# A change to a kernel

A Trainium2 kernel in raw Bass. Each change is traced through the code before it is run; then its result is given, and at the end why.

## The inputs

From the reference program:

~~~python
D_MODEL = 1024
BATCH = 1
SEQ = 256
DEPTH = 2
GRID_W = 64
CTX_LEN = 256
CHUNK = 64
SHORT_CONV = 3
GLA_HEADS = 4
GLA_DK = 128
GLA_DV = 256
GLA_GATE_RANK = 16
GLA_GATE_TAU = 16.0
SSD_HEADS = 16
SSD_HEADDIM = 64
SSD_STATE = 128
SSD_GROUPS = 2
DT_MIN = 0.001
DT_MAX = 0.1
CONF_CH = D_MODEL
CONF_KERNEL = 31
GDN_HEADS = 8
GDN_DK = 128
GDN_DV = 128
N_EXPERTS = 16
EC_CAPACITY = 2
EXPERT_FF = D_MODEL
GLA_QK = GLA_HEADS * GLA_DK
GLA_V = GLA_HEADS * GLA_DV
SSD_INNER = SSD_HEADS * SSD_HEADDIM
SSD_BC = SSD_GROUPS * SSD_STATE
GDN_QK = GDN_HEADS * GDN_DK
GDN_V = GDN_HEADS * GDN_DV
AB_SPLITS = (GLA_QK, GLA_QK, GLA_V, GLA_V, 2 * GLA_GATE_RANK, SSD_INNER, SSD_INNER, SSD_BC, SSD_BC, 2 * SSD_HEADS)
IN_AB = 2 * GLA_QK + 2 * GLA_V + 2 * GLA_GATE_RANK + 2 * SSD_INNER + 2 * SSD_BC + 2 * SSD_HEADS
AB_MIX = GLA_V + SSD_INNER
CD_SPLITS = (CONF_CH, CONF_CH, GDN_QK, GDN_QK, GDN_V, GDN_V, 2 * GDN_HEADS, 2 * GDN_HEADS)
CD_MIX = CONF_CH + GDN_V
~~~

The reference program's inputs, by name, type and shape:

~~~text
x: float32 [1, 256, 1024]
c: float32 [1, 1024]
ctx: float32 [1, 256, 1024]
c_ctx: float32 [1024]
mod_w: float32 [2, 1024, 6144]
mod_b: float32 [2, 6144]
norm1_g: float32 [2, 1024]
norm2_g: float32 [2, 1024]
ab_w_in: float32 [1, 1024, 5696]
ab_b_in: float32 [1, 5696]
ab_w_out: float32 [1, 2048, 1024]
ab_b_out: float32 [1, 1024]
gla_w_gate2: float32 [1, 2, 16, 512]
gla_b_gate2: float32 [1, 2, 512]
gla_norm_g: float32 [1, 1024]
ssd_conv_w: float32 [1, 3, 1536]
ssd_conv_b: float32 [1, 1536]
ssd_dt_bias: float32 [1, 2, 16]
ssd_a_log: float32 [1, 2, 16]
ssd_d: float32 [1, 16]
ssd_norm_g: float32 [1, 1024]
cd_w_in: float32 [1, 1024, 6176]
cd_b_in: float32 [1, 6176]
cd_w_out: float32 [1, 2048, 1024]
cd_b_out: float32 [1, 1024]
conf_dw_w: float32 [1, 31, 1024]
conf_dw_b: float32 [1, 1024]
conf_ln_g: float32 [1, 1024]
conf_ln_b: float32 [1, 1024]
gdn_conv_w: float32 [1, 3, 3072]
gdn_a_log: float32 [1, 2, 8]
gdn_dt_bias: float32 [1, 2, 8]
gdn_norm_g: float32 [1, 1024]
moe_router: float32 [2, 1024, 16]
moe_w1: float32 [2, 16, 1024, 1024]
moe_w3: float32 [2, 16, 1024, 1024]
moe_w2: float32 [2, 16, 1024, 1024]
final_norm_g: float32 [1024]
~~~

## The kernel

This version passes the check below. Parts that the changes do not touch are left out, as marked.

~~~python
from contextlib import ExitStack
import concourse.bass as bass
from concourse import mybir
ALU = mybir.AluOpType
ACT = mybir.ActivationFunctionType
F32 = mybir.dt.float32
I32 = mybir.dt.int32
BF16 = mybir.dt.bfloat16
AX = mybir.AxisListType
P = 128
D = 1024
KD = D // P
# ... lines 13 to 25 left out
COLS = [("mod_b0", 48), ("mod_b1", 48), ("norm1", 16), ("norm2", 16), ("final", 8), ("cvec", 16),
        ("ab_b", 45), ("ab_bout", 8), ("gla_bg", 8), ("gla_g", 8), ("ssd_cw", 36), ("ssd_cb", 12),
        ("ssd_g", 8), ("ssd_dtb", 1), ("ssd_alog", 1), ("cd_b", 49), ("cd_bout", 8), ("conf_w", 248),
        ("conf_b", 8), ("conf_g", 8), ("conf_bb", 8), ("gdn_cw", 72), ("gdn_g", 8), ("gdn_dtb", 1),
        ("gdn_alog", 1)]
COL_AT = {}
NCOLS = 0
for _name, _width in COLS:
    COL_AT[_name] = NCOLS
    NCOLS += _width
AB_GLA = [("small", 0)] + [("q", i) for i in range(4)] + [("k", i) for i in range(4)] \
    + [("v", i) for i in range(8)] + [("r", i) for i in range(8)]
AB_SSD = [("xs", i) for i in range(8)] + [("bm", 0), ("bm", 1), ("cm", 0), ("cm", 1)] + [("z", i) for i in range(8)]
# ... lines 39 to 52 stand in the diff
RING = 3
MOE_ORDER = [("w1", 0, 0), ("w1", 0, 1), ("w3", 0, 0), ("w3", 0, 1), ("w1", 1, 0), ("w1", 1, 1),
# ... lines 55 to 64 left out
def hybrid_backbone(nc, A, out):
    rg = Ring()
    with ExitStack() as ctx:
# ... lines 68 to 75 left out
        cols = sb("cols", [P, NCOLS])
        modT = sb("modT", [P, 2, 12, 4, 2])
        afac = sb("afac", [P, 2, 2, KD, 2])
# ... lines 79 to 93 left out
        def col(name, i=0, n=1):
            return cols[:, COL_AT[name] + i:COL_AT[name] + i + n]
        def mod(layer, part, k, s):
            return modT[:, layer, 2 * part + k // 4, k % 4, s:s + 1]
        with ExitStack() as st:
# ... lines 99 to 117 left out
            with ExitStack() as s2:
# ... lines 119 to 128 left out
                alog_e = sb("alog_e", [P, 1], F32, s2)
                dtc, ac, sp_w, sp_l, sp_z, sp_u = [x[:, i, :] for i in range(6)]
# ... lines 131 to 198 left out
        S = {}
        def sg(name):
            if name not in S:
                S[name] = sem(name)
            return S[name]
# ... lines 204 to 216 left out
        def load_group(sp, n, stage, i):
# ... lines 218 to 231 left out
            elif stage in ("about", "cdout"):
                w = A["ab_wo"] if stage == "about" else A["cd_wo"]
                sp.dma_start(ring[:, s, :, :], w[i:i + 4].rearrange("c p n -> p c n")).then_inc(landed[s], 16)
        GLA_KINDS = {"small": ("plain", False, True), "q": ("plain", False, True), "k": ("plain", False, True),
                     "v": ("plain", True, True), "r": ("silu", False, True)}
        SSD_KINDS = {"z": ("silu", False, True), "xs": ("conv", True, True), "bm": ("conv", True, True),
# ... lines 238 to 241 left out
        def plan(stage, tiles, kinds, bias, bias0):
            made = []
            for j, (kind, i) in enumerate(tiles):
                how, turn, both = kinds[kind]
                made.append(dict(group=rg.first[stage] + j // 8, place=j % 8, kind=kind, i=i, how=how,
                                 no=counts["tile"], last=j % 8 == 7 or j == len(tiles) - 1,
                                 turn=counts["turn"] if turn else None, conv=counts["conv"] if how == "conv" else None,
                                 c0=0 if both else SEQ, bias=col(bias, bias0 + j)))
# ... lines 250 to 252 left out
            return made
        PLAN = {"gla": plan("gla", AB_GLA, GLA_KINDS, "ab_b", 0), "ssd": plan("ssd", AB_SSD, SSD_KINDS, "ab_b", len(AB_GLA)),
# ... lines 255 to 265 left out
        conv_turn = [p["turn"] for made in PLAN.values() for p in made if p["conv"] is not None]
# ... lines 267 to 271 left out
        def _(sp):
            sp.dma_start(cols[:, :], A["cols"]).then_inc(consts_in, 16)
# ... lines 274 to 286 left out
        def _(pe):
# ... lines 288 to 290 left out
            def modulation(layer, r):
# ... lines 292 to 298 stand in the diff
                    w = slot(first + kh).rearrange("p g (k n) -> p g k n", k=4)
                    for k in range(4):
                        for g in range(4):
                            last = mm(ps[6][32 * g:32 * g + 32, :], act_c[:, 4 * kh + k, :], w[:, g, k, :],
                                      start=(kh == 0 and k == 0), stop=(kh == 1 and k == 3),
                                      tile_position=(0, 32 * g))
                    last.then_inc(w_used, 1)
                pe.drain().then_inc(sg("mod_rows"), 1)
# ... lines 307 to 314 stand in the diff
            def norm(i, cw):
# ... lines 316 to 320 left out
            def gla_gate(n):
                h, d = n // 2, n % 2
                if n == 0:
                    pe.wait_ge(consts_in, 64)
                    pe.wait_ge(sg("proj_evacuated"), 1)
# ... lines 326 to 328 left out
            def project(made, lag=2, gates=None, ready=None):
                for j in range(len(made) + lag):
                    if j < len(made):
                        p = made[j]
                        if p["place"] == 0:
                            group_in(p["group"])
                        if p["no"] >= 4:
                            pe.wait_ge(sg("proj_evacuated"), p["no"] - 3)
                        w = slot(p["group"]).rearrange("p a (b k c) -> p (a b) k c", b=2, k=KD)[:, p["place"]]
                        for k in range(KD):
                            if j == 0 and ready is not None:
                                pe.wait_ge(sg("h_ready"), ready + k + 1)
                            last = mm(ps[p["no"] % 4][:, p["c0"]:T], w[:, k, :], hT[:, k, p["c0"]:T],
                                      start=(k == 0), stop=(k == KD - 1))
                        last.then_inc(sg("proj_done"), 1)
                        if p["last"]:
                            pe.drain().then_inc(w_used, 1)
                    if gates and j % 3 == 1 and j < 24:
                        gates(j // 3)
                    if j >= lag and made[j - lag]["turn"] is not None:
                        p = made[j - lag]
                        m = p["turn"]
                        pe.wait_ge(sg("turn_ready"), m + 1)
                        if m >= 2:
                            pe.wait_ge(sg("turn_copied"), m - 1)
                        src = turn_source(p)
                        for t in range(p["c0"] // P, NT):
                            last = nc.tensor.transpose(ps[4 + m % 2][:, t * P:(t + 1) * P], src[:, t * P:(t + 1) * P], ident[:, :])
                        last.then_inc(sg("turn_done"), 1)
            def gla():
# ... lines 359 to 397 left out
                for h in range(GH):
# ... lines 399 to 404 left out
                            last = nc.tensor.transpose(ps[2 * (h % 2) + e][:, t * P:(t + 1) * P], src, ident[:, :])
# ... lines 406 to 411 stand in the diff
                mm(ps[2][:, 0:256], ones[:, :], albuf[:, :, :], start=True, stop=True).then_inc(sg("gate_cums_turned"), 1)
            def ssd():
                prime(pe, "ssd_bc")
                prime(pe, "ssd_y")
                for g in range(2):
# ... lines 417 to 422 left out
                    for d in range(2):
                        n = 2 * g + d
                        order = [0, 1, 2, 3] if d == 0 else [1, 0, 3, 2]
                        def decays(k, hp):
# ... lines 427 to 429 left out
                            mm(ps[hp][:, :].rearrange("p (t i) -> p t i", t=NT), identb[:, :], m_far[:, d:d + 1, :].broadcast_to([P, NT, P]),
# ... lines 431 to 632 left out
            def experts(layer, streams):
                first = rg.first[f"moe{layer}"]
                q0 = Q * layer
                with pe.Fori(0, Q) as q:
# ... lines 637 to 694 left out
                    for dt in range(KD):
# ... lines 696 to 700 left out
                            last = mm(ps[7 if dt % 2 else 4][:, 256 * s:256 * s + 256], yex[s][:, dt * P:(dt + 1) * P],
                                      gateT[:, s, bass.ds(q, 1), :], start=True, stop=True, skip_group_check=True)
# ... lines 703 to 723 stand in the diff
            experts(0, (0, 1))
# ... lines 725 to 731 stand in the diff
            pe.wait_ge(sg("conf_done"), 1)
            out_projection("cdout", 1, lambda k: conf[:, k, :] if k < 8 else og[:, k - 8, :], SEQ)
# ... lines 734 to 740 left out
        def _(act):
            A_ = nc.scalar.activation
            def conditioning():
                act.wait_ge(sg("cond_zeroed"), 1)
                A_(act_c[:, :, 0:2], col("cvec", 0, 16).rearrange("p (s k) -> p k s", s=2), ACT.Silu).then_inc(sg("cond_ready"), 1)
            def modulation(layer, r):
# ... lines 747 to 752 stand in the diff
                    act.wait_ge(consts_in, 48)
# ... lines 754 to 756 left out
                    A_(hT[:, k, T - cw:T], x[:, k, T - cw:T], ACT.Square).then_inc(sg("norm_squares"), 1)
# ... lines 758 to 768 stand in the diff
                        if s == 0 and cw < T:
                            continue
                        cc = slice(s * SEQ, (s + 1) * SEQ)
                        last = A_(hT[:, k, cc], hT[:, k, cc], ACT.Identity, bias=mod(layer, 3 * which, k, s),
                                  scale=afac[:, layer, which, k, s:s + 1])
                    last.then_inc(sg("h_ready"), 1)
            def gla_logits(n):
                h, d = n // 2, n % 2
                act.wait_ge(sg("gla_gz"), n + 1)
                A_(gz, ps[6 + n % 2][:, :], ACT.Identity, bias=col("gla_bg", 4 * d + h)).then_inc(sg("gla_z"), 1)
            def gla_softplus(n):
                act.wait_ge(sg("gla_absz"), n + 1)
                A_(gu, gu, ACT.Exp, scale=-1.0)
                if n:
# ... lines 783 to 789 stand in the diff
                    act.drain()
                    for t in range(NT if first == 0 else 2):
                        A_(mrow[:, t * P:t * P + P], v[:, p["i"], t, :], ACT.Square, accum_out=rkq[:, p["i"], first + t:first + t + 1])
                def finish_conv(p):
                    c = p["conv"]
                    act.wait_ge(sg("conv_done"), c + 1)
                    to = conv_sum(p)[:, p["c0"]:T] if dest(p) is None else dest(p)
                    A_(to, conv_sum(p)[:, p["c0"]:T], ACT.Silu, bias=conv_bias(p)).then_inc(sg("conv_silu"), 1)
                    if p["turn"] is not None:
                        act.drain().then_inc(sg("turn_ready"), 1)
                waiting = None
                for j, p in enumerate(made):
                    bank, c0 = ps[p["no"] % 4], p["c0"]
                    act.wait_ge(sg("proj_done"), p["no"] + 1)
                    if p["how"] == "conv":
# ... lines 805 to 810 left out
                        A_(conv_pad(p)[:, s0:2, 1:SEQ + 1], bank[:, c0:T].rearrange("p (s t) -> p s t", t=SEQ), ACT.Identity,
                           bias=p["bias"]).then_inc(sg("proj_evacuated"), 1)
                        act.drain().then_inc(sg("conv_in"), 1)
                    elif p["how"] in ("gate", "glu"):
# ... lines 815 to 817 left out
                        A_(gsig[i % 2] if p["how"] == "gate" else gval[i % 2], bank[:, SEQ:T],
                           ACT.Sigmoid if p["how"] == "gate" else ACT.Identity, bias=p["bias"]).then_inc(sg("proj_evacuated"), 1)
                        if p["how"] == "glu":
                            act.drain().then_inc(sg("glu_in"), 1)
                    elif p["turn"] is not None:
                        if p["turn"] >= 2:
                            act.wait_ge(sg("turn_done"), p["turn"] - 1)
                        A_(turn_source(p), bank[:, :], ACT.Identity, bias=p["bias"]).then_inc(sg("proj_evacuated"), 1)
                        act.drain().then_inc(sg("turn_ready"), 1)
                    else:
                        A_(dest(p), bank[:, c0:T], ACT.Silu if p["how"] == "silu" else ACT.Identity,
                           bias=p["bias"]).then_inc(sg("proj_evacuated"), 1)
                    if gates and j % 3 == 1:
                        gla_logits(j // 3)
                    if gates and j % 3 == 2:
                        gla_softplus(j // 3)
                    if waiting is not None:
                        finish_conv(waiting)
# ... lines 836 to 841 stand in the diff
                    if p["kind"] in ("k", "q") and p["turn"] is not None:
                        kq_squares(p)
            def conformer_norm():
# ... lines 845 to 851 left out
                for k in range(KD):
                    act.wait_ge(sg("conf_scaled"), k + 1)
                    A_(conf[:, k, :], conf[:, k, :], ACT.Silu, bias=col("conf_bb", k), scale=col("conf_g", k))
                act.drain().then_inc(sg("conf_done"), 1)
            def gdn_gates():
                act.wait_ge(sg("root_in"), 5)
                A_(rkq[:, :, :], rkq[:, :, :], ACT.Sqrt).then_inc(sg("root_out"), 1)
                act.wait_ge(sg("sp_abs"), 2)
                A_(gcb[64:128, :], small[64:128, :], ACT.Sigmoid)
                A_(Um[0][0:64, :], Um[0][0:64, :], ACT.Exp, scale=-1.0).then_inc(sg("sp_u"), 1)
                A_(alogx[0:64, :], cols[0:64, COL_AT["gdn_alog"]:COL_AT["gdn_alog"] + 1], ACT.Exp)
                act.wait_ge(sg("sp_w"), 2)
                A_(Xm[0][0:64, :], Ym[0][0:64, :], ACT.Ln).then_inc(sg("sp_ln"), 1)
                act.wait_ge(sg("gate_gap"), 2)
                A_(egl2, egl2, ACT.Exp)
                A_(egc, gcT, ACT.Exp)
                A_(ekd, ekd, ACT.Exp).then_inc(sg("gate_exps"), 1)
            def gdn():
                def decays(h):
                    act.wait_ge(sg("gdn_kT"), h + 1)
                    A_(kc, ps[0][:, :], ACT.Copy)
                    for d in range(2):
                        act.wait_ge(sg("gdn_bc"), 4 * h + d + 1)
                        for t in range(NT):
                            last = A_(dec[d][:, t * P:t * P + P], ps[4 - d][:, t * P:t * P + P], ACT.Exp, bias=gcT[:, t, d, bass.ds(h, 1)], scale=-1.0)
                        last.then_inc(sg("gdn_decay"), 1)
                def head(h, more):
                    act.wait_ge(sg("gdn_o"), h)
                    A_(qc, ps[1][:, 0:SEQ], ACT.Copy).then_inc(sg("gdn_kc"), 1)
                    for d in range(2):
                        act.wait_ge(sg("gdn_bc"), 4 * h + d + 3)
                        for t in range(2):
                            last = A_(aqk[d][:, t * P:t * P + P], ps[6 + d][:, t * P:t * P + P], ACT.Exp, bias=ngcT[:, 2 + t, d, bass.ds(h, 1)])
# ... lines 885 to 904 left out
            def out_projection(layer, streams):
                act.wait_ge(sg("out_bias"), layer + 1)
                for c in range(8):
# ... lines 908 to 910 left out
                    for s in streams:
                        cc = slice(s * SEQ, (s + 1) * SEQ)
                        last = A_(hT[:, c % 2, cc], ps[c % 4][:, cc], ACT.Identity, bias=gbias[:, c, s:s + 1], scale=mod(layer, 2, c, s))
                    last.then_inc(sg("out_scaled"), 1)
            def route(layer, streams):
                n = 2 * len(streams)
                for m in range(2 * n):
# ... lines 918 to 920 left out
                    if m == 1:
                        act.wait_ge(sg("logits_shifted"), layer + 1)
                        A_(aff[:, NT - n:NT, :], aff[:, NT - n:NT, :], ACT.Exp).then_inc(sg("aff_exp"), 1)
            def experts(layer, streams):
                q0 = Q * layer
                with act.Fori(0, Q) as q:
# ... lines 927 to 944 left out
                    for hd in range(2):
                        act.wait_ge(sg("moe_y"), n + hd + 1)
                        act.wait_ge(sg("moe_sum"), 8 * q + 8 * q0)
# ... lines 948 to 964 stand in the diff
                    for d in range(2):
                        n = 2 * g + d
                        with act.Fori(0, 4) as pair:
                            for hp in range(2):
# ... lines 969 to 971 left out
                                for t in range(NT):
                                    last = A_(seg[hp][:, t * P:t * P + P], ps[hp][:, t * P:t * P + P], ACT.Exp,
# ... lines 974 to 980 left out
            def gla():
                def exps(n, d):
                    g = gcum[:, bass.ds(n, 1), :].rearrange("p a c -> p (a c)")
                    act.wait_ge(sg("gla_gap"), n + 1)
                    A_(QG[d], g, ACT.Exp, scale=1.0 / 16)
                    A_(K0[d], g, ACT.Exp, scale=-1.0 / 16)
                    A_(egl[:, d, :], g.rearrange("p (c j) -> p c j", j=CH)[:, :, CH - 1 if d == 0 else 0], ACT.Exp, scale=1.0 / 16)
                    A_(K1[d], K1[d], ACT.Exp, scale=1.0 / 16).then_inc(sg("gla_exps"), 1)
# ... lines 989 to 1016 left out
            def dest(p):
# ... lines 1018 to 1024 left out
            def ssd_conv_bias(p):
                return col("ssd_cb", {"xs": 0, "bm": 8, "cm": 10}[p["kind"]] + p["i"])
            act.dma_start(dsk[:, :], A["ssd_d"].broadcast_to([P, SH])).then_inc(consts_in, 16)
            act.wait_ge(consts_in, 48)
            conditioning()
            norm(0, 0, 0, T)
# ... lines 1031 to 1054 stand in the diff
            act.wait_ge(sg("x_ready"), 3)
            act.dma_start(router[:, :, :], A["router"][1]).then_inc(sg("router_in"), 16)
# ... lines 1057 to 1061 left out
        def _(dve):
            V = nc.vector
            def modulation(layer, r):
                dve.wait_ge(sg("mod_turned"), 3 * layer + r + 1)
                src = ps[7][:, :].rearrange("p (q g s) -> p g q s", q=4, g=4)[:, :, :, 0:2]
# ... lines 1067 to 1078 stand in the diff
                    V.tensor_tensor(hT[:, k, T - cw:T], xk, xk, ALU.mult).then_inc(sg("norm_squares2"), 1)
            def norm(i, cw):
# ... lines 1081 to 1083 left out
                V.tensor_scalar(rstd[:, c0:T], ps[7][:, 0:cw], 1.0 / D, 1e-6, ALU.mult, ALU.add).then_inc(sg("norm_ms"), 1)
# ... lines 1085 to 1094 left out
            def gla_sums(n):
# ... lines 1096 to 1099 left out
                V.tensor_tensor_scan(rev(gcum[:, n, :]), rst64[:, :], rev(gm), 0.0, ALU.mult, ALU.add).then_inc(sg("gla_scanned"), 1)
            def project(made, dest, taps=None, gates=False):
                def conformer_taps(i, lo, hi):
                    y = conf[:, i, :].rearrange("p (r c) -> p r c", r=ROWS)
                    for w in range(lo, hi):
                        if w == 0:
                            V.tensor_scalar(y, gluR[:, i, :, 0:GW], col("conf_w", i), col("conf_b", i), ALU.mult, ALU.add)
                        else:
                            V.scalar_tensor_tensor(y, gluR[:, i, :, w:w + GW], col("conf_w", 8 * w + i), y, ALU.mult, ALU.add)
                        dve.drain()
                glu_at = {j + n: (p["i"], lo, hi) for j, p in enumerate(made) if p["how"] == "glu" for n, (lo, hi) in enumerate(CONF_STEPS)}
                for j in range(len(made) + 2):
                    if j < len(made) and made[j]["how"] == "glu":
                        i = made[j]["i"]
# ... lines 1114 to 1117 left out
                    if j < len(made) and made[j]["how"] == "conv":
                        p = made[j]
# ... lines 1120 to 1127 left out
                        if c >= 2:
                            dve.wait_ge(sg("conv_silu"), c - 1)
                            before = conv_turn[c - 2]
                            if before is not None:
# ... lines 1132 to 1136 left out
                        V.scalar_tensor_tensor(to, pad[:, s0:2, 0:SEQ], w[0], to, ALU.mult, ALU.add)
                        dve.drain()
                        V.scalar_tensor_tensor(to, pad[:, s0:2, 2:SEQ + 2], w[2], to, ALU.mult, ALU.add).then_inc(sg("conv_done"), 1)
                    if j >= 2 and made[j - 2]["turn"] is not None:
                        p = made[j - 2]
                        dve.wait_ge(sg("turn_done"), p["turn"] + 1)
                        V.tensor_copy(dest(p), ps[4 + p["turn"] % 2][:, p["c0"]:T].rearrange("p (t c) -> p t c", c=P)).then_inc(sg("turn_copied"), 1)
                    if gates and 1 <= j < 24 and j % 3 == 1:
                        gla_magnitude(j // 3)
                    if gates and j >= 3 and j % 3 == 0:
                        gla_sums(j // 3 - 1)
                    if j in glu_at:
# ... lines 1149 to 1154 stand in the diff
                for k in range(KD):
                    V.tensor_tensor(conf[:, k, :], conf[:, k, :], rstd[:, 0:SEQ], ALU.subtract).then_inc(sg("conf_centered"), 1)
                dve.wait_ge(sg("conf_sums"), 2)
                dve.drain()
                V.tensor_scalar(rstd[:, 0:SEQ], ps[7][:, 0:SEQ], 1.0 / D, 1e-5, ALU.mult, ALU.add).then_inc(sg("root_in"), 1)
# ... lines 1160 to 1164 left out
            def gdn_gates():
                V.tensor_scalar(rkq[:, :, :], rkq[:, :, :], 1e-6, None, ALU.add).then_inc(sg("root_in"), 1)
# ... lines 1167 to 1172 left out
                V.tensor_scalar(z[rows], small[rows, :], cols[rows, COL_AT["gdn_dtb"]:COL_AT["gdn_dtb"] + 1], None, ALU.add)
                dve.drain()
                V.scalar_tensor_tensor(u[rows], z[rows], -1.0, z[rows], ALU.mult, ALU.max).then_inc(sg("sp_abs"), 1)
# ... lines 1176 to 1178 left out
                V.tensor_tensor_scan(gcb[0:32, :], rst128[0:32, :], w[0:32, :], 0.0, ALU.mult, ALU.add)
                V.tensor_tensor_scan(gcb[32:64, ::-1], rst128[32:64, :], w[32:64, ::-1], 0.0, ALU.mult, ALU.add)
# ... lines 1181 to 1199 left out
            def gdn():
# ... lines 1201 to 1204 left out
                def normed(h):
                    kh, qh = [v[:, bass.ds(h, 1)].rearrange("p a t c -> p (a t) c") for v in (k_t, q_t)]
                    rk = rkq[:, bass.ds(h, 1), :].rearrange("p a t -> p (a t)").unsqueeze(2)
                    V.tensor_tensor(t4(kts), kh, rk[:, 0:4].broadcast_to([P, NT, P]), ALU.mult)
                    V.tensor_tensor(t4(qts), qh, rk[:, 4:6].broadcast_to([P, 2, P]), ALU.mult).then_inc(sg("gdn_ktq"), 1)
                def solve(h, more):
                    def gate(v, t, d):
                        return v[:, t, d, bass.ds(h, 1)]
                    def gates(v, d):
                        return v[:, :, d, bass.ds(h, 1)].broadcast_to([P, NT, P])
# ... lines 1215 to 1240 left out
                    for l in range(6):
# ... lines 1242 to 1247 left out
                        if l < 2:
                            V.tensor_tensor(t4(vb[l]), head(v_t), gates(btT, l), ALU.mult)
                            V.tensor_tensor(t4(kbe[l]), t4(kts), gates(beg, l), ALU.mult).then_inc(sg("gdn_rhs"), 1)
# ... lines 1251 to 1253 left out
                    for i in range(NT):
# ... lines 1255 to 1262 left out
                        if i < 3:
                            for d in range(2):
# ... lines 1265 to 1268 left out
                                else:
                                    V.scalar_tensor_tensor(Sg[d], Sg[d], gate(egl2, t, d), ps[3 * d + 2][:, P:2 * P], ALU.mult, ALU.add).then_inc(sg("gdn_S"), 1)
# ... lines 1271 to 1288 left out
                V.tensor_scalar(onr[:, :, :], onr[:, :, :], 1.0 / P, 1e-6, ALU.mult, ALU.add).then_inc(sg("root_in"), 1)
# ... lines 1290 to 1292 left out
                for g in range(4):
                    og2 = q_t[:, 2 * g:2 * g + 2, :, :]
                    V.tensor_tensor(og2, og2, onr[:, 2 * g:2 * g + 2, :].unsqueeze(3).broadcast_to([P, 2, 2, P]), ALU.mult).then_inc(sg("head_normed"), 1)
# ... lines 1296 to 1301 left out
            def final():
                squares(SEQ)
                dve.wait_ge(sg("norm_sums"), 5)
                V.tensor_scalar(rstd[:, SEQ:T], ps[7][:, 0:SEQ], 1.0 / D, 1e-6, ALU.mult, ALU.add).then_inc(sg("norm_ms"), 1)
# ... lines 1306 to 1311 left out
            def out_projection(layer, streams, bias):
# ... lines 1313 to 1318 left out
                for c in range(8):
                    dve.wait_ge(sg("out_scaled"), 8 * layer + c + 1)
                    cc = slice(0 if 0 in streams else SEQ, T)
                    last = V.tensor_tensor(x[:, c, cc], x[:, c, cc], hT[:, c % 2, cc], ALU.add).then_inc(sg("out_added"), 1)
                dve.drain().then_inc(sg("x_ready"), 1)
            def route(layer, streams):
# ... lines 1325 to 1363 left out
                for s in streams:
                    for tt in range(2):
                        pv = pick[:, s, tt, :].rearrange("p (e c) -> p e c", e=E)
                        V.tensor_tensor(pv, slotT[:, tt, 32 * s:32 * s + E].unsqueeze(2).broadcast_to([P, E, CAP]),
                                        iota1[:, :].unsqueeze(1).broadcast_to([P, E, CAP]), ALU.is_equal)
                dve.drain().then_inc(sg("picks"), 1)
                for s in streams:
                    for tt in range(2):
                        V.tensor_tensor(pgate[:, s, tt, :].rearrange("p (e c) -> p e c", e=E), pick[:, s, tt, :].rearrange("p (e c) -> p e c", e=E),
                                        aff[:, 2 * s + tt, :].unsqueeze(2).broadcast_to([P, E, CAP]), ALU.mult)
# ... lines 1374 to 1379 left out
            def experts(layer, streams):
                q0 = Q * layer
                with dve.Fori(0, Q) as q:
# ... lines 1383 to 1389 left out
                    for dt in range(KD):
                        dve.wait_ge(sg("moe_sum"), 8 * q + 8 * q0 + dt + 1)
                        for s in streams:
                            cc = slice(s * SEQ, (s + 1) * SEQ)
                            last = V.scalar_tensor_tensor(x[:, dt, cc], ps[7 if dt % 2 else 4][:, cc], mod(layer, 5, dt, s),
                                                          x[:, dt, cc], ALU.mult, ALU.add)
                        last.then_inc(sg("moe_added"), 1)
                dve.drain().then_inc(sg("x_ready"), 1)
            def softplus_tail(rows, z, u, w, l, to):
                dve.wait_ge(sg("sp_u"), 1 if rows.start else 2)
                V.tensor_scalar(w[rows], u[rows], 1.0, None, ALU.add).then_inc(sg("sp_w"), 1)
                dve.drain()
                V.tensor_scalar(to[rows], w[rows], -1.0, TINY, ALU.add, ALU.add)
# ... lines 1403 to 1406 left out
                dve.wait_ge(sg("sp_ln"), 1 if rows.start else 2)
                dve.drain()
                V.scalar_tensor_tensor(to[rows], l[rows], TINY, to[rows], ALU.add, ALU.mult)
                dve.drain()
                V.scalar_tensor_tensor(to[rows], z[rows], 0.0, to[rows], ALU.max, ALU.add)
                dve.drain()
            def ssd_gates():
# ... lines 1414 to 1418 left out
                V.tensor_scalar(sp_z[rows, :], small[rows, :], cols[rows, COL_AT["ssd_dtb"]:COL_AT["ssd_dtb"] + 1], None, ALU.add)
                dve.drain()
                V.scalar_tensor_tensor(sp_u[rows, :], sp_z[rows, :], -1.0, sp_z[rows, :], ALU.mult, ALU.max).then_inc(sg("sp_abs"), 1)
                softplus_tail(rows, sp_z, sp_u, sp_w, sp_l, dtc)
                V.tensor_scalar(sp_w[rows, :], dtc[rows, :], alog_e[rows, :], -1.0, ALU.mult, ALU.mult)
                dve.drain()
                V.tensor_tensor_scan(ac[64:96, :], rst128[64:96, :], sp_w[64:96, :], 0.0, ALU.mult, ALU.add)
                V.tensor_tensor_scan(ac[96:128, ::-1], rst128[96:128, :], sp_w[96:128, ::-1], 0.0, ALU.mult, ALU.add)
                dve.drain()
                for t in range(NT):
                    for d in range(2):
# ... lines 1430 to 1436 stand in the diff
                V.tensor_scalar(nacT[:, :, :], ps[1][:, :].rearrange("p (t r) -> p t r", t=NT)[:, :, 64:128], -1.0, None, ALU.mult)
                dve.drain()
                V.tensor_tensor(dtw[:, :, :], ps[2][:, 0:256].rearrange("p (t r) -> p t r", t=NT), acT[:, :, :], ALU.subtract).then_inc(sg("gate_gap"), 1)
# ... lines 1440 to 1445 stand in the diff
                for g in range(2):
# ... lines 1447 to 1449 left out
                    for d in range(2):
# ... lines 1451 to 1453 left out
                        def spread(v, t):
                            return v[:, t, r0:r0 + 8].rearrange("p (c a) -> p c a", a=2).unsqueeze(3).broadcast_to([P, 4, 2, 64])
# ... lines 1456 to 1462 left out
                        for i in range(3):
# ... lines 1464 to 1469 left out
                            else:
                                V.tensor_tensor(s_in[:, i, :], s_in[:, i, :], ps[1 + i][:, :], ALU.add)
                            dve.drain().then_inc(sg("ssd_state"), 1)
                        for i in range(3):
# ... lines 1474 to 1479 left out
                            V.tensor_tensor(yt, yt, wv[i % 2], ALU.add)
                        dve.drain()
                        with dve.Fori(0, 4) as pair:
# ... lines 1483 to 1491 left out
                            for hp in range(2):
# ... lines 1493 to 1495 left out
                                V.tensor_tensor(yh, yh, ps[2 + hp][:, :].rearrange("p (t c) -> p t c", t=NT)[:, :, 64 * hp:64 * hp + 64],
                                                ALU.add).then_inc(sg("ssd_y_added"), 1)
# ... lines 1498 to 1501 left out
                for g in range(2):
                    dve.wait_ge(sg("ssd_sums"), g + 1)
                    V.tensor_scalar(rstd[:, :], ps[4 + g][:, :], 1.0 / 512, 1e-6, ALU.mult, ALU.add).then_inc(sg("root_in"), 1)
# ... lines 1505 to 1510 left out
            def gla():
# ... lines 1512 to 1523 left out
                def direction(h, d, more):
# ... lines 1525 to 1532 left out
                    V.copy_predicated(attm[:, d, :, :], m_gla[:, d:d + 1, :].broadcast_to([P, NT, P]),
# ... lines 1534 to 1539 left out
                    for a, b in zip(order, order[1:]):
# ... lines 1541 to 1543 left out
                        else:
                            last = V.scalar_tensor_tensor(sS[:, b, :], sS[:, a, :], egl[:, d, a:a + 1], kv, ALU.mult, ALU.add)
# ... lines 1546 to 1561 left out
                for a in range(2):
                    V.tensor_reduce(ssq[:, a, :, :].rearrange("p h t -> p (h t)"), x[:, 4 * a:4 * a + 4, :].rearrange("p a (t e) -> p (a t) e", t=2),
                                    AX.X, ALU.add)
                dve.drain()
                V.tensor_scalar(ssq[:, :, :, :], ssq[:, :, :, :], 1.0 / GDV, 1e-6, ALU.mult, ALU.add).then_inc(sg("root_in"), 1)
# ... lines 1567 to 1569 left out
                for h in range(GH):
                    for a in range(2):
                        oh = (g_k if a else g_q)[:, h, :].rearrange("p (t e) -> p t e", t=2)
                        last = V.tensor_tensor(oh, oh, ssq[:, a, h, :].unsqueeze(2).broadcast_to([P, 2, GDV]), ALU.mult)
                    last.then_inc(sg("head_normed"), 1)
                for h in range(GH):
                    dve.wait_ge(sg("head_turned"), h + 1)
                    for e in range(2):
                        c = 2 * h + e
                        last = V.scalar_tensor_tensor(mixA[:, c, :], ps[2 * (h % 2) + e][:, :], col("gla_g", c), mixA[:, c, :], ALU.mult, ALU.mult)
                    last.then_inc(sg("head_mixed"), 1)
            def dest(p):
# ... lines 1582 to 1584 left out
            def cd_taps(p):
                return [col("gdn_cw", 24 * w + 8 * "qkv".index(p["kind"]) + p["i"]) for w in range(3)]
            def ssd_taps(p):
                return [col("ssd_cw", 12 * w + {"xs": 0, "bm": 8, "cm": 10}[p["kind"]] + p["i"]) for w in range(3)]
# ... lines 1589 to 1614 stand in the diff
            norm(3, SEQ)
            route(1, (1,))
# ... lines 1617 to 1619 left out
        def _(pool):
# ... lines 1621 to 1649 left out
            def ssd():
                pool.wait_ge(sg("gate_cums"), 1)
                pool.wait_ge(sg("gate_gap"), 1)
                for t in range(NT):
                    G.tensor_tensor(heads(ysb[:, t, :]), xs_t[:, :, t, :].rearrange("p c (a b) -> p c a b", a=2),
                                    dsk[:, :].rearrange("p (c a) -> p c a", a=2).unsqueeze(3).broadcast_to([P, 8, 2, 64]), ALU.mult)
                pool.drain().then_inc(sg("ssd_skip"), 1)
                prime(pool, "ssd_row")
                for g in range(2):
                    for d in range(2):
                        with pool.Fori(0, 4) as pair:
                            for hp in range(2):
                                k = 16 * g + 8 * d + 2 + 2 * pair + hp
                                pool.wait_ge(sg("ssd_bc"), k - 1)
                                G.tensor_tensor(row[hp], ac[:, :], ident[:, bass.ds(2 * pair + 64 + 32 * d + 8 * g + hp, 1)].broadcast_to([P, T]),
                                                ALU.mult).then_inc(sg("ssd_row"), 1)
            def gdn():
# ... lines 1667 to 1684 left out
                with pool.Fori(0, KD) as h:
                    pool.wait_ge(sg("gdn_bc"), 4 * h)
                    for d in range(2):
                        G.tensor_tensor(grow[d], gcb, ident[:, bass.ds(h + 32 * d, 1)].broadcast_to([P, T]), ALU.mult).then_inc(sg("gdn_row"), 1)
                    for l in range(6):
                        for d in range(2):
# ... lines 1691 to 1695 left out
                            G.tensor_tensor(Bm[d].rearrange("p (t c) -> p t c", c=P), Um[d].rearrange("p (t c) -> p t c", c=P),
                                            lvm[:, l + 1:l + 2, :].broadcast_to([P, NT, P]), ALU.mult).then_inc(sg("gdn_bt"), 1)
# ... lines 1698 to 1798 left out
~~~

## The check

Each version is built for the chip and then run in the instruction-level simulator with its race detector on. The run must end, and the outputs must be finite and agree with the reference within bounds. A version can fail by a data race, a semaphore race, a deadlock, NaN or inf, wrong values, a read of memory that it has not written, or a refusal by the build. The simulator fills memory that was never written with NaN and refuses most reads of bytes that still belong to an earlier tile. The race detector takes semaphore waits and drains, with what follows from them, as order. Queue order serves between TensorE's matmuls and transposes, except in the row-tile case below; on another engine it does not order a compute instruction's write after an earlier compute instruction's read, whatever the distance. It also counts as data races, when nothing orders them, two engines on one PSUM bank and 32-partition quadrant, reads included; two matmuls from different row tiles of one tiling mode into one bank and quadrant; and two Pool instructions in which different Q7 cores both read or both write the same 16 partitions, the cores being counted from each operand's start partition. A wait on an engine's compute instruction covers its earlier compute instructions. Most reads of SBUF or PSUM bytes last written under another tensor's name are refused, padding included.

## Change 1, to the kernel above

~~~diff
--- before.py
+++ after.py
@@ -39,14 +39,18 @@
 CD_ALL = [("small", 0)] + [(k, i) for i in range(8) for k in ("gb", "ga", "k", "v", "og", "q")]
 CONF_STEPS = [(0, 7), (7, 13), (13, 19), (19, 25), (25, 31)]
 def weight_groups():
-    g = [(f"mod0{r}", i, 4) for r in range(3) for i in range(2)]
+    def mod(layer, r):
+        return [(f"mod{layer}{r}", i, 4) for i in range(2)]
+    g = mod(0, 0)
     g += [("gla", 8 * i, 1) for i in range(4)]
-    g += [("mod10", i, 4) for i in range(2)]
+    g += mod(0, 1)
     g += [("ssd", 8 * i, 1) for i in range(3)]
-    g += [(f"mod1{r}", i, 4) for r in range(1, 3) for i in range(2)]
+    g += mod(0, 2)
     g += [("about", 4 * i, 1) for i in range(2)]
+    g += mod(1, 0)
     g += [("moe0", i, 1) for i in range(12 * Q)]
     g += [("cd", 8 * i, 1) for i in range(7)]
+    g += mod(1, 1) + mod(1, 2)
     g += [("cdout", 4 * i, 1) for i in range(2)]
     g += [("moe1", i, 1) for i in range(12 * Q)]
     return g
@@ -292,7 +296,7 @@
                 first = rg.first[f"mod{layer}{r}"]
                 if layer == 0 and r == 0:
                     pe.wait_ge(sg("cond_ready"), 1)
-                elif (layer, r) != (1, 0):
+                else:
                     pe.wait_ge(sg("mod_row_copied"), 3 * layer + r)
                 for kh in range(2):
                     group_in(first + kh)
@@ -307,8 +311,10 @@
                 pe.wait_ge(sg("mod_row_copied"), 3 * layer + r + 1)
                 if layer == 0 and r == 0:
                     pe.wait_ge(sg("norm_ms"), 1)
-                elif (layer, r) != (1, 0):
+                else:
                     pe.wait_ge(sg("mod_added"), 3 * layer + r)
+                    if r == 0:
+                        pe.wait_ge(sg("norm_ms"), 2)
                 for q in range(4):
                     nc.tensor.transpose(ps[7][:, q * P:(q + 1) * P], mrow[:, q * P:(q + 1) * P], ident[:, :])
                 pe.drain().then_inc(sg("mod_turned"), 1)
@@ -406,6 +412,7 @@
                     last.then_inc(sg("head_turned"), 1)
             def ssd_gates():
                 pe.wait_ge(sg("gate_cums"), 1)
+                pe.wait_ge(sg("proj_evacuated"), len(PLAN["gla"]) + len(PLAN["ssd"]))
                 for t in range(NT):
                     nc.tensor.transpose(ps[0][:, t * P:(t + 1) * P], dtc[:, t * P:(t + 1) * P], ident[:, :])
                     nc.tensor.transpose(ps[1][:, t * P:(t + 1) * P], ac[:, t * P:(t + 1) * P], ident[:, :])
@@ -703,21 +710,20 @@
                         last.then_inc(sg("moe_sum"), 1)
             pe.wait_ge(consts_made, 1)
             norm(0, T)
-            for r in range(3):
-                modulation(0, r)
+            modulation(0, 0)
             project(PLAN["gla"], gates=gla_gate, ready=0)
             pe.wait_ge(sg("gla_zeroed"), 1)
             gla()
             pe.wait_ge(sg("head_mixed"), GH)
-            modulation(1, 0)
+            modulation(0, 1)
             project(PLAN["ssd"])
-            modulation(1, 1)
             ssd_gates()
+            modulation(0, 2)
             ssd()
-            modulation(1, 2)
             pe.wait_ge(sg("ssd_mixed"), 2)
             out_projection("about", 0, lambda k: (mixA if k < 8 else zmix)[:, k % 8, :], 0)
             norm(1, T)
+            modulation(1, 0)
             pe.wait_ge(sg("h_ready"), 2 * KD)
             route(0, (0, 1))
             pe.wait_ge(sg("routed"), 1)
@@ -725,7 +731,9 @@
             pe.wait_ge(sg("x_ready"), 2)
             norm(2, T)
             project(PLAN["cd"], ready=2 * KD)
+            modulation(1, 1)
             conformer_norm()
+            modulation(1, 2)
             gdn_gates()
             gdn()
             pe.wait_ge(sg("head_mixed"), GH + 1)
@@ -747,6 +755,7 @@
                 act.wait_ge(sg("mod_rows"), 3 * layer + r + 1)
                 if 3 * layer + r:
                     act.wait_ge(sg("mod_turned"), 3 * layer + r)
+                act.drain()
                 A_(mrow[:, :], ps[6][:, :], ACT.Copy).then_inc(sg("mod_row_copied"), 1)
             def norm(i, layer, which, cw):
                 if i == 0:
@@ -758,11 +767,10 @@
                 act.wait_ge(sg("norm_ms"), i + 1)
                 A_(rstd[:, T - cw:T], rstd[:, T - cw:T], ACT.Sqrt).then_inc(sg("norm_root"), 1)
                 if i == 0:
-                    for r in range(3):
-                        modulation(0, r)
+                    modulation(0, 0)
                 if layer is None:
                     return
-                act.wait_ge(sg("afac_ready"), layer + 1)
+                act.wait_ge(sg("afac_ready"), 2 * layer + which + 1)
                 for k in range(KD):
                     act.wait_ge(sg("norm_scaled"), 8 * i + k + 1)
                     for s in range(2):
@@ -783,7 +791,7 @@
                     act.wait_ge(sg("gla_scanned"), n)
                 act.drain()
                 A_(gl, gu, ACT.Ln, bias=1.0).then_inc(sg("gla_lnz"), 1)
-            def project(made, dest, conv_bias=None, gates=False):
+            def project(made, dest, conv_bias=None, gates=False, between=None):
                 def kq_squares(p):
                     act.wait_ge(sg("turn_copied"), p["turn"] + 1)
                     first, v = (0, k_t) if p["kind"] == "k" else (4, q_t)
@@ -836,6 +844,8 @@
                     waiting = p if p["how"] == "conv" else None
                     if j >= 4 and made[j - 4]["kind"] in ("k", "q") and made[j - 4]["turn"] is not None:
                         kq_squares(made[j - 4])
+                    if between is not None:
+                        between(j)
                 if waiting is not None:
                     finish_conv(waiting)
                 for p in made[-4:]:
@@ -948,17 +958,20 @@
                         for s in streams:
                             last = A_(yex[s][:, 512 * hd:512 * hd + 512], ps[(5 if hd == 0 else 2) + s][:, :], ACT.Copy)
                         last.then_inc(sg("moe_ycopied"), 1)
+            def ssd_softplus(j):
+                if j == 13:
+                    act.wait_ge(sg("sp_abs"), 1)
+                    A_(alog_e[64:128, :], cols[64:128, COL_AT["ssd_alog"]:COL_AT["ssd_alog"] + 1], ACT.Exp)
+                    A_(sp_u[64:128, :], sp_u[64:128, :], ACT.Exp, scale=-1.0).then_inc(sg("sp_u"), 1)
+                if j == 14:
+                    act.wait_ge(sg("sp_w"), 1)
+                    A_(sp_l[64:128, :], sp_w[64:128, :], ACT.Ln).then_inc(sg("sp_ln"), 1)
             def ssd_gates():
-                act.wait_ge(sg("sp_abs"), 1)
-                A_(sp_u[64:128, :], sp_u[64:128, :], ACT.Exp, scale=-1.0).then_inc(sg("sp_u"), 1)
-                A_(alog_e[64:128, :], cols[64:128, COL_AT["ssd_alog"]:COL_AT["ssd_alog"] + 1], ACT.Exp)
-                act.wait_ge(sg("sp_w"), 1)
-                A_(sp_l[64:128, :], sp_w[64:128, :], ACT.Ln).then_inc(sg("sp_ln"), 1)
-                modulation(1, 1)
                 act.wait_ge(sg("gate_gap"), 1)
                 A_(eal[:, :, :], ps[2][:, 0:256].rearrange("p (t r) -> p t r", t=NT), ACT.Exp)
                 A_(cdec[:, :, :], acT[:, :, :], ACT.Exp)
                 A_(dtw[:, :, :], dtw[:, :, :], ACT.Exp).then_inc(sg("gate_exps"), 1)
+                modulation(0, 2)
             def ssd():
                 prime(act, "ssd_decay")
                 for g in range(2):
@@ -1031,24 +1044,26 @@
             act.dma_start(w2p[:, :, :], A["w2p"]).then_inc(consts_in, 16)
             project(PLAN["gla"], dest, gates=True)
             gla()
-            modulation(1, 0)
+            modulation(0, 1)
             act.wait_ge(sg("conv_pads"), 1)
-            project(PLAN["ssd"], dest, ssd_conv_bias)
+            project(PLAN["ssd"], dest, ssd_conv_bias, between=ssd_softplus)
             ssd_gates()
             ssd()
-            modulation(1, 2)
             act.wait_ge(sg("ssd_mixed"), 2)
             act.dma_start(x[:, :, :], A["xT"].rearrange("(k p) t -> p k t", p=P)).then_inc(sg("x_again"), 16)
             out_projection(0, (0, 1))
             act.wait_ge(sg("x_ready"), 1)
             act.dma_start(router[:, :, :], A["router"][0]).then_inc(sg("router_in"), 16)
             norm(1, 0, 1, T)
+            modulation(1, 0)
             route(0, (0, 1))
             experts(0, (0, 1))
             norm(2, 1, 0, T)
             act.wait_ge(sg("cd_consts"), 1)
             project(PLAN["cd"], dest, lambda p: 0.0)
+            modulation(1, 1)
             conformer_norm()
+            modulation(1, 2)
             gdn_gates()
             gdn()
             out_projection(1, (1,))
@@ -1067,12 +1082,11 @@
                 bias = col(f"mod_b{layer}", 16 * r, 16).rearrange("p (g q) -> p g q", g=4).unsqueeze(3).broadcast_to([P, 4, 4, 2])
                 V.tensor_tensor(modT[:, layer, 4 * r:4 * r + 4, :, :], src, bias, ALU.add)
                 dve.drain().then_inc(sg("mod_added"), 1)
-                if r == 2:
-                    for w in range(2):
-                        sc = modT[:, layer, 6 * w + 2:6 * w + 4, :, :].rearrange("p a b s -> p (a b) s")
-                        g = col("norm1" if w == 0 else "norm2", 8 * layer, 8).unsqueeze(2).broadcast_to([P, KD, 2])
-                        last = V.scalar_tensor_tensor(afac[:, layer, w, :, :], sc, 1.0, g, ALU.add, ALU.mult)
-                    last.then_inc(sg("afac_ready"), 1)
+                if r != 1:
+                    w = r // 2
+                    sc = modT[:, layer, 6 * w + 2:6 * w + 4, :, :].rearrange("p a b s -> p (a b) s")
+                    g = col("norm1" if w == 0 else "norm2", 8 * layer, 8).unsqueeze(2).broadcast_to([P, KD, 2])
+                    V.scalar_tensor_tensor(afac[:, layer, w, :, :], sc, 1.0, g, ALU.add, ALU.mult).then_inc(sg("afac_ready"), 1)
             def squares(cw):
                 for k in range(KD // 2, KD):
                     xk = x[:, k, T - cw:T]
@@ -1149,6 +1163,7 @@
                         conformer_taps(*glu_at[j])
             def conformer_norm():
                 dve.drain().then_inc(sg("conf_ready"), 1)
+                modulation(1, 1)
                 dve.wait_ge(sg("conf_sums"), 1)
                 V.tensor_scalar(rstd[:, 0:SEQ], ps[6][:, 0:SEQ], 1.0 / D, None, ALU.mult)
                 dve.drain()
@@ -1430,7 +1445,6 @@
                         e = t * P + edge(d)
                         last = V.tensor_scalar(albuf[:, t, 32 * d:32 * d + 32], ident[:, 64 + 32 * d:96 + 32 * d], ac[:, e:e + 1], None, ALU.mult)
                 last.then_inc(sg("gate_cums"), 1)
-                modulation(1, 1)
                 dve.wait_ge(sg("gate_cums_turned"), 1)
                 V.tensor_copy(dtT[:, :, :], ps[0][:, :].rearrange("p (t r) -> p t r", t=NT)[:, :, 64:128])
                 V.tensor_copy(acT[:, :, :], ps[1][:, :].rearrange("p (t r) -> p t r", t=NT)[:, :, 64:128])
@@ -1440,6 +1454,7 @@
                 dve.wait_ge(sg("gate_exps"), 1)
                 V.tensor_tensor(dtw[:, :, :], dtw[:, :, :], dtT[:, :, :], ALU.mult)
                 dve.drain()
+                modulation(0, 2)
             def ssd():
                 prime(dve, "ssd_mat")
                 prime(dve, "ssd_y_added")
@@ -1589,26 +1604,26 @@
             dve.wait_ge(consts_in, 48)
             V.memset(act_c[:, :, :], 0.0).then_inc(sg("cond_zeroed"), 1)
             norm(0, T)
-            for r in range(3):
-                modulation(0, r)
+            modulation(0, 0)
             project(PLAN["gla"], dest, gates=True)
             gla()
-            modulation(1, 0)
+            modulation(0, 1)
             V.memset(cpad[:, :, :, 0:1], 0.0)
             V.memset(cpad[:, :, :, SEQ + 1:SEQ + 2], 0.0)
             dve.drain().then_inc(sg("conv_pads"), 1)
             project(PLAN["ssd"], dest, ssd_taps)
             ssd_gates()
             ssd()
-            modulation(1, 2)
             out_projection(0, (0, 1), "ab_bout")
             norm(1, T)
+            modulation(1, 0)
             route(0, (0, 1))
             experts(0, (0, 1))
             norm(2, T)
             dve.wait_ge(sg("cd_consts"), 1)
             project(PLAN["cd"], dest, cd_taps)
             conformer_norm()
+            modulation(1, 2)
             gdn_gates()
             gdn()
             out_projection(1, (1,), "cd_bout")
~~~

### Trace

1. Hunks in order:
- `weight_groups`: weight-ring order becomes mod00, gla, mod01, ssd, mod02, about, mod10, moe0, cd, mod11, mod12, cdout, moe1.
- PE `modulation`: ps[6] guard on `mod_row_copied`, ps[7] guard on `mod_added`; (1,0) gains `norm_ms` 2.
- PE `ssd_gates`: new `proj_evacuated` wait before ps[0..2].
- PE body: six modulations moved.
- ACT `modulation`: drain before `mrow`; `norm` does only (0,0) inside; `afac_ready` threshold changes.
- ACT `project`: `between(j)`; `ssd_softplus` at j 13 and 14 touches alog_e, sp_u, sp_l; `ssd_gates` loses those and ends with modulation(0,2).
- DVE `modulation`: one afac half at r 0 and one at r 2; calls moved in `conformer_norm`, `ssd_gates` and the body.

2. Is the ring order the order of use? PE runs modulation(0,0), gla, (0,1), ssd, (0,2), about, (1,0), moe0, cd, (1,1), (1,2), cdout, moe1. It matches the list group by group. Total before moe0: 2+4+2+3+2+2+2 = 17; formerly 6+4+2+3+4+2 = 21. With RING = 3, moe0 starts in slot 2 instead of 0. Each trip of the Fori uses 12 groups, so the slot pattern repeats inside the Fori. moe1 starts at 17+12Q+7+4+2 = 30+12Q, as before. PE takes `first = rg.first[f"moe{layer}"]`, a computed base; the Fori slot and wait arithmetic is left out, so whether it accepts remainder 2 stays unseen.

3. Do the modulation counts hold? The index 3*layer+r runs 0..5 in the same order on PE, ACT and DVE. For index 3, ACT waits `mod_rows` 4 and `mod_turned` 3, copies, and raises `mod_row_copied` to 4; PE has waited for 3 before ps[6], waits 4, then `mod_added` 3 and `norm_ms` 2. All come from earlier work.

4. Does each norm get its factors? `afac_ready` rises after (0,0), (0,2), (1,0), (1,2): values 1, 2, 3, 4. Thresholds `2 * layer + which + 1` are 1, 2, 3, 4 for norms 0..3. Modulation r writes modT 4r..4r+3. w=0 reads 2..3, from r=0; w=1 reads 8..9, from r=2. The bias of norm2 is part 3 (6..7) and the out gate part 2 (4..5), both r=1, done earlier. The drain before `mod_added` separates the modT write from its reread.

5. Does ACT at j=13 block on a DVE that has not finished its own projection? `sp_abs` is raised in DVE `ssd_gates`, after all of DVE `project(PLAN["ssd"])`. AB_SSD has 12 conv tiles (xs 8, bm 2, cm 2), then 8 z. z is `("silu", False, True)`, so DVE asks nothing of z. The last conv, local 11, is evacuated at ACT j=11, and `finish_conv(waiting)` for it runs at j=12. All `conv_silu` and `turn_ready` increments therefore precede the wait at j=13.

6. Can PE deliver the last turns meanwhile? A turn of local tile 11 would occur at PE j=13, after issuing tile 13. Tile no is 25+13=38 and needs `proj_evacuated` 35, that is local tiles through 9. ACT has done 0..13 by then. DVE gets `turn_done`, ends its loop and raises `sp_abs`. ACT raises `sp_u`; DVE answers with `sp_w`; ACT at j=14 takes the Ln. No cycle appears.

7. Is alog_e ready for DVE? Its Exp now stands before the sp_u Exp that carries `then_inc(sg("sp_u"), 1)`, and a wait on that instruction covers the earlier one. DVE waits `sp_u` in `softplus_tail` before reading alog_e. The sp_l write follows DVE's `sp_w`; DVE reads it after `sp_ln`. Operands are SBUF and rows 64:128 on both sides.

8. Gate sums can now be ready while z tiles still fill banks 0..3. PE would overwrite ps[0..2] in `ssd_gates`. The line `pe.wait_ge(sg("proj_evacuated"), len(PLAN["gla"]) + len(PLAN["ssd"]))` asks 25+20 = 45, reached at the last z tile. ACT does not need `gate_gap` until after that tile. The bank conflict is closed.

9. modulation(0,2) follows. ACT does its exps first, then copies ps[6]; DVE waits `gate_exps`, then `mod_turned` 3. PE needs `mod_row_copied` 3 and `mod_added` 2. This terminates. DVE then reads ps[7]; PE enters `ssd()`, whose first writes (417 to 422) are left out. A write to ps[7] there would need an order with that read.

10. (1,0): norm(1) sums in ps[7] are read by DVE before `norm_ms` 2, which PE waits for. The later `h_ready` 16 does not order DVE's modulation read of ps[7]; the banks of `route` are left out. By `experts`, `routed` and further DVE work intervene.

11. (1,1): does PE overwrite ps[7] while norm(2) reads it? `project(PLAN["cd"], ready=2 * KD)` waits for h_ready, which ACT raises after `norm_ms` 3, so that read is past. `kq_squares` scratch writes to mrow precede the new `act.drain()`. PE's earlier mrow transposes ended with a drain before the cd tiles that lead to those squares.

12. `conformer_norm`: DVE raises `conf_ready`, then does modulation(1,1), before it reads conf_sums. PE's conf sums into ps[6] follow ACT's copy through `mod_row_copied` 5. The ps[7] sums are of centered data, which DVE produces after its modulation read. For (1,2), ACT finishes `conformer_norm` through `conf_scaled` before copying the row, so ps[7] has been read before PE's transposes. No wait among the printed lines closes a cycle. The PE banks of `gdn_gates` are left out.

13. Weighing: the riskiest new access is PE's write to ps[0..2] beside the z evacuation, closed by the `proj_evacuated` 45 wait; the riskiest new wait is `sp_abs` at j=13, closed by conv 11 finishing at j=12. What remains rests on unseen lines: the moe0 ring remainder of 2, and the ps[7] order at entry to `ssd`, `route` and `gdn_gates`. The printed lines show no fault, so the forecast is that the version passes, with a ps[7] data race as the main alternative.

Verdict before the run: it passes the check (chance of passing: 69 in 100).

### Result

The version passed the check. It also gave the right result on a Trainium2 chip.

## Why change 1 passed

A near version failed with a data race:

~~~text
PsumBankConflict: PSUM bank conflict (core 0): PE WRITE(bank1) and the earlier Activation READ(bank1) both use PSUM bank 1, partitions 0-31, and nothing orders them: the earlier instruction is Activation instruction #166 and engine PE is only synchronized with Activation instructions through #165.
Prior Instruction I-5009 : ACT Activation wait:S[proj_done]>=42 out=[dt.float32@zmix_set+2048:[[4096, 128], [1, 512]]] in=[dt.float32@bank1_set:[[512, 128], [1, 512]], dt.float32@cols_set+193:[[690, 128], [1, 1]], 1, 0] func=ActivationFunctionType.Silu  update:S[proj_evacuated]++1
[cut]
~~~

From that version to this one:

~~~diff
--- before.py
+++ after.py
@@ -413,4 +413,5 @@
             def ssd_gates():
                 pe.wait_ge(sg("gate_cums"), 1)
+                pe.wait_ge(sg("proj_evacuated"), len(PLAN["gla"]) + len(PLAN["ssd"]))
                 for t in range(NT):
                     nc.tensor.transpose(ps[0][:, t * P:(t + 1) * P], dtc[:, t * P:(t + 1) * P], ident[:, :])
@@ -755,4 +756,5 @@
                 if 3 * layer + r:
                     act.wait_ge(sg("mod_turned"), 3 * layer + r)
+                act.drain()
                 A_(mrow[:, :], ps[6][:, :], ACT.Copy).then_inc(sg("mod_row_copied"), 1)
             def norm(i, layer, which, cw):
~~~

The easiest place to break is PE `ssd_gates`. ACT now produces the softplus inside its projection, at j = 13 and 14, so `gate_cums` can rise while z tiles are still being evacuated. PE then writes ps[0], ps[1] and ps[2].

The projection's own guard, `pe.wait_ge(sg("proj_evacuated"), p["no"] - 3)`, ends at tile 44 with value 41, which covers tiles 0..40. The wait on `gate_cums` reaches back only to `sp_ln` after tile 39. Tiles 41..44, in banks 1, 2, 3 and 0, stay unordered.

The near version's message shows exactly this. Its read waits on `S[proj_done]>=42`, so it is tile 41, z tile 4, in bank 1, and PE is synchronized only through the instruction before it. The printed part of the message does not show the PE instruction; likely it is the transpose of `ac` into ps[1].

The added wait asks `len(PLAN["gla"]) + len(PLAN["ssd"])` = 25 + 20 = 45, so all evacuations are done. The other differing line, `act.drain()` in ACT `modulation`, is not on this path: ACT's `modulation(0, 2)` runs only after its `gate_gap` wait, which PE's writes to ps[0..2] precede. The old kernel was protected because ACT ran its softplus after the whole projection, so `gate_cums` implied the evacuations. The deciding rule comes from the check and the message: two engines on one bank and quadrant need an order. The Trainium skill's PSUM page states the same hazard for the chip.

The trace in hindsight. Step 8 decided it: it named ps[0..2] beside the z evacuation and the wait for 45, which is the near version's fault. Steps 5 and 6 rightly cleared the early `sp_abs` wait: conv tile 11 finishes at j = 12, and PE tile 38 needs only 35 evacuations.

One count in step 1 is false: the PE body moves five modulations, not six, because `modulation(0, 0)` keeps its place after `norm(0, T)`. Nothing later rests on that count. Recounted: 17 groups before `moe0` against 21, and `moe1` at 30+12Q in both.

Steps 2, 9, 10 and 12 left doubts on unprinted lines: the ring remainder of 2, and ps[7] at entry to `ssd`, `route` and `gdn_gates`. The simulator pass settles these for the checker. The separate chip run gave the right result, without showing which hidden line orders each access.

To carry over. When work is moved earlier into a projection loop, recount what its completion semaphore still implies: here `gate_cums` no longer covered the last five PSUM evacuations, and the projection's own guard covered only the first of them, so the bank reuse needed its own wait.
